# A change to a kernel

A Trainium2 kernel in Tile. Each change is traced through the code before it is run; then its result is given, and at the end why.

## The inputs

From the reference program:

~~~python
D_MODEL = 1024
BATCH = 1
SEQ = 1024
DEPTH = 2
ROPE_THETA = 10000.0
QBLOCK = 128
NORM_EPS = 1e-6
NEG_INF = -1e30
MLA_HEADS = 8
MLA_Q_LORA = 384
MLA_KV_LORA = 256
MLA_NOPE = 64
MLA_ROPE = 32
MLA_V = 64
SWA_HEADS = 8
SWA_KV_HEADS = 2
SWA_HD = 64
SWA_WINDOW = 128
DIFF_HEADS = 4
DIFF_HD = 64
FOX_HEADS = 8
FOX_HD = 64
FORGET_BIAS_MEAN = 3.0
EVEN_WIDTH = MLA_HEADS * MLA_V + SWA_HEADS * SWA_HD
ODD_WIDTH = DIFF_HEADS * 2 * DIFF_HD + FOX_HEADS * FOX_HD
EVEN_SPLITS = [MLA_Q_LORA, MLA_KV_LORA, MLA_ROPE, SWA_HEADS * SWA_HD,
               SWA_KV_HEADS * SWA_HD, SWA_KV_HEADS * SWA_HD, EVEN_WIDTH]
ODD_SPLITS = [DIFF_HEADS * 2 * DIFF_HD, DIFF_HEADS * 2 * DIFF_HD, DIFF_HEADS * 2 * DIFF_HD,
              FOX_HEADS * FOX_HD, FOX_HEADS * FOX_HD, FOX_HEADS * FOX_HD, FOX_HEADS, ODD_WIDTH]
EVEN_IN = sum(EVEN_SPLITS)
ODD_IN = sum(ODD_SPLITS)
kernel_name = 'hybrid_mla_swa_diff_fox_block'
_drawn_inputs = setup_inputs
def setup_inputs(seed: int = 0) -> dict:
    key = jax.random.key(seed)
    ks = jax.random.split(key, 20)
    n_even = (DEPTH + 1) // 2
    n_odd = DEPTH // 2
    def nrm(k, shape, std):
        return std * jax.random.normal(k, shape, jnp.float32)
    return {
        'x': nrm(ks[0], (BATCH, SEQ, D_MODEL), 1.0),
        'c': nrm(ks[1], (BATCH, D_MODEL), 1.0),
        'w_ada': nrm(ks[2], (DEPTH, D_MODEL, 3 * D_MODEL), 0.5 * D_MODEL ** -0.5),
        'b_ada': nrm(ks[3], (DEPTH, 3 * D_MODEL), 0.01),
        'g_pre': 1.0 + nrm(ks[4], (DEPTH, D_MODEL), 0.02),
        'g_post': 1.0 + nrm(ks[5], (DEPTH, D_MODEL), 0.02),
        'ev_w_in': nrm(ks[6], (n_even, D_MODEL, EVEN_IN), D_MODEL ** -0.5),
        'ev_q_norm': 1.0 + nrm(ks[7], (n_even, MLA_Q_LORA), 0.02),
        'ev_kv_norm': 1.0 + nrm(ks[8], (n_even, MLA_KV_LORA), 0.02),
        'ev_w_uq': nrm(ks[9], (n_even, MLA_Q_LORA, MLA_HEADS * (MLA_NOPE + MLA_ROPE)), MLA_Q_LORA ** -0.5),
        'ev_w_ukv': nrm(ks[10], (n_even, MLA_KV_LORA, MLA_HEADS * (MLA_NOPE + MLA_V)), MLA_KV_LORA ** -0.5),
        'ev_sinks': nrm(ks[11], (n_even, SWA_HEADS), 0.5),
        'ev_w_out': nrm(ks[12], (n_even, EVEN_WIDTH, D_MODEL), EVEN_WIDTH ** -0.5),
        'od_w_in': nrm(ks[13], (n_odd, D_MODEL, ODD_IN), D_MODEL ** -0.5),
        'od_forget_bias': FORGET_BIAS_MEAN + nrm(ks[14], (n_odd, FOX_HEADS), 0.5),
        'od_lambda': nrm(ks[15], (n_odd, 4, DIFF_HD), 0.1),
        'od_subln': 1.0 + nrm(ks[16], (n_odd, 2 * DIFF_HD), 0.02),
        'od_w_out': nrm(ks[17], (n_odd, ODD_WIDTH, D_MODEL), ODD_WIDTH ** -0.5),
    }
def setup_inputs(seed=0):
    import zlib
    import numpy as np
    out = dict(_drawn_inputs(seed))
    spreads = {}
    factors = {'b_ada': 3.006,
     'g_pre': 5.278,
     'g_post': 6.526,
     'ev_q_norm': 8.0,
     'ev_kv_norm': 8.0,
     'ev_sinks': 8.0,
     'od_subln': 8.0}
    for name, (base, spread) in spreads.items():
        noise = np.random.default_rng([zlib.crc32(name.encode()), seed]).standard_normal(out[name].shape)
        drawn = base * np.exp(spread * noise) if base else spread * noise
        out[name] = __import__('jax').numpy.asarray(drawn.astype(out[name].dtype))
    for name, factor in factors.items():
        out[name] = (out[name] * factor).astype(out[name].dtype)
    return out
~~~

## The kernel

This version passes the check below. Parts that the changes do not touch are left out, as marked.

~~~python
import math
from contextlib import ExitStack
import numpy as np
import concourse.bass as bass
import concourse.tile as tile
from concourse import mybir
from concourse._compat import with_exitstack
F32 = mybir.dt.float32
F32R = mybir.dt.float32r
I32 = mybir.dt.int32
BF16 = mybir.dt.bfloat16
AF = mybir.ActivationFunctionType
ALU = mybir.AluOpType
PSUM = bass.MemoryType.PSUM
DRAM = bass.MemoryType.DRAM
NEG = -1.0e30
BIG = 3.0e38
EPS = 1e-6
C = 512
LAM_INIT = 0.8 - 0.6 * math.exp(-0.3 * 1)
# ... lines 21 to 27 stand in the diff
        self.sb = ctx.enter_context(tc.tile_pool(name="sb", bufs=1))
        self.ps = ctx.enter_context(tc.tile_pool(name="ps", bufs=1, space=PSUM))
        self.dr = ctx.enter_context(tc.tile_pool(name="dr", bufs=1, space=DRAM))
        self.sb2 = None
        self.BUFS = dict(self.BUFS)
        self.n = 0
        d = lambda name, shape: self.dr.tile(shape, F32, name=name, tag=name)
        self.x1d = d("x1d", [2, 128, 8, C])
        self.ogd = d("ogd", [2, 8, 2, 128, C])
# ... lines 37 to 44 left out
    EARLY = ("h", "wr", "wh", "wl", "t", "x8", "sm", "qk", "g")
    PE = mybir.EngineType.PE
    def t(self, tag, shape, dt=F32, bufs=None, pool=None):
        self.n += 1
        pool = pool or (self.sb if tag in self.EARLY else self.sb2)
        return pool.tile(shape, dt, name=f"{tag}_{self.n}", tag=tag, bufs=bufs or self.BUFS[tag])
    def tmp(self):
        return self.t("t", [128, C])
    def hl(self, tag):
# ... lines 54 to 60 stand in the diff
    def small(self, n=1):
        return self.t("sm", [128, 4])[:, :n]
    def split(self, hi, lo, src, lo_eng=None):
# ... lines 64 to 99 stand in the diff
                    p = self.bank(dense)[:m, :cols]
                    for kc in range(nk):
                        self.kstep(p, w, k0 + kc, src[ch][kc], kc == 0, kc == nk - 1)
                        yield 0.65 * cols / C
                        if kc == 1 and late:
                            late.pop(0)()
                    f = use(ch, p)
                    if f:
                        late.append(f)
            if mark and mark(n):
                yield ("mark", mark(n))
        for f in late:
            f()
    def squares(self, tiles):
        nc = self.nc
        for i, t in enumerate(tiles):
# ... lines 116 to 119 left out
            else:
                nc.vector.tensor_tensor(out=acc, in0=acc, in1=s, op=ALU.add)
        return acc
    def rstd(self, s, n):
        nc = self.nc
        nb = s.shape[-1] // 128
        p = self.psum("pt")
        for b in range(nb):
            nc.tensor.matmul(p[:, b:b + 1], s[:, b * 128:b * 128 + 128], self.ones, start=True, stop=True)
        v, w, y = (self.small(nb) for _ in range(3))
        nc.vector.tensor_scalar(v, p[:, :nb], 1.0 / n, EPS, op0=ALU.mult, op1=ALU.add)
        nc.vector.tensor_scalar(y.bitcast(I32), v.bitcast(I32), -0.5, 1597463007.0, op0=ALU.mult, op1=ALU.add)
        for _ in range(3):
            nc.vector.scalar_tensor_tensor(out=w, in0=v, scalar=-0.5, in1=y, op0=ALU.mult, op1=ALU.mult)
            nc.vector.tensor_tensor(out=w, in0=w, in1=y, op=ALU.mult)
            nc.vector.scalar_tensor_tensor(out=y, in0=w, scalar=1.5, in1=y, op0=ALU.add, op1=ALU.mult)
        r = self.psum("pt")[:, :nb * 128]
# ... lines 137 to 140 left out
    def setup(self):
        nc, I = self.nc, self.I
        self.vecs = self.const("vecs", [128, I["vecs"].shape[1]])
        nc.sync.dma_start(self.vecs, I["vecs"])
# ... lines 145 to 150 left out
        nc.scalar.activation(th, self.v_c, AF.Tanh, scale=0.5)
        nc.vector.tensor_scalar(th, th, 0.5, 0.5, op0=ALU.mult, op1=ALU.add)
# ... lines 153 to 156 left out
        nc.sync.dma_start(self.ident, I["ident"])
    def setup2(self):
        nc, I = self.nc, self.I
        tri = self.tmp()
        nc.sync.dma_start(tri[:, :256], I["masks"])
        self.mask = self.const("mask", [128, 1024], BF16)
        nc.vector.memset(self.mask[:, :896], 0.0)
        nc.vector.tensor_copy(self.mask[:, 896:], tri[:, 128:256])
# ... lines 165 to 171 left out
        nc.sync.dma_start(lp[:, :256], I["lam"])
        l2 = self.t("sm8", [128, 8], bufs=1, pool=self.sb)
        for i in range(2):
# ... lines 175 to 177 left out
            nc.vector.tensor_reduce(out=l2[:, i:i + 1], in_=pr, axis=mybir.AxisListType.X, op=ALU.add)
        nc.scalar.activation(l2[:, 0:2], l2[:, 0:2], AF.Exp)
        self.nlam = self.const("nlam", [128, 1])
        nc.vector.scalar_tensor_tensor(out=self.nlam, in0=l2[:, 1:2], scalar=-LAM_INIT, in1=l2[:, 0:1],
                                       op0=ALU.add, op1=ALU.subtract)
# ... lines 183 to 186 left out
        nc.sync.dma_start(self.rc, I["rc"])
        nc.sync.dma_start(self.rs, I["rs"])
    def ada(self, l, w, tiles, a, raw, quick=False, direct=8):
        nc = self.nc
        n = 128 * len(tiles)
        a = a[:, :n]
        rest = []
        for kc in range(8):
            r = raw()[:, :n]
            nc.sync.dma_start(r, w(kc))
            if kc >= direct:
                rest.append(r)
            elif kc and (quick or quick is None and kc % 2):
                nc.vector.scalar_tensor_tensor(out=a, in0=r, scalar=self.sc[:, kc:kc + 1], in1=a,
                                               op0=ALU.mult, op1=ALU.add)
            else:
                nc.scalar.activation(r if kc else a, r, AF.Copy, scale=self.sc[:, kc:kc + 1])
                if kc:
                    nc.gpsimd.tensor_tensor(out=a, in0=a, in1=r, op=ALU.add)
            yield 1.0
        with self.tc.high_priority(offset=60 if quick else 0):
            self.mod_tiles(l, tiles, a, rest, direct)
    def mod_tiles(self, l, tiles, a, rest, direct):
        nc = self.nc
        p = self.psum("pt")
        for j in range(len(tiles)):
            parts = [(r, self.sc[:, direct + i:direct + i + 1]) for i, r in enumerate(rest)] + [(a, self.ones)]
            for i, (r, f) in enumerate(parts):
                nc.tensor.matmul(p[:, j:j + 1], r[:, j * 128:j * 128 + 128], f, start=(i == 0), stop=(i == len(parts) - 1))
        runs = []
        for j, t in enumerate(tiles):
            if runs and t == runs[-1][1] + runs[-1][2] and t % 8:
                runs[-1][2] += 1
            else:
                runs.append([j, t, 1])
        for j, t, n in runs:
            m = self.mod[l][:, t:t + n]
            nc.vector.tensor_tensor(out=m, in0=p[:, j:j + n], in1=self.v_bada[:, l * 24 + t:l * 24 + t + n], op=ALU.add)
            if t // 8 == 1:
                nc.vector.scalar_tensor_tensor(out=m, in0=m, scalar=1.0, in1=self.v_gpre[:, l * 8 + t - 8:l * 8 + t - 8 + n],
                                               op0=ALU.add, op1=ALU.mult)
            elif t // 8 == 2:
# ... lines 229 to 239 stand in the diff
        nc.vector.scalar_tensor_tensor(out=x, in0=x, scalar=a, in1=r, op0=ALU.mult, op1=ALU.mult)
        hi, lo = self.hl("h")
        if kc % 2:
            nc.scalar.activation(x, x, AF.Identity, bias=b)
            self.split(hi, lo, x, nc.gpsimd)
        else:
            nc.scalar.activation(hi, x, AF.Identity, bias=b)
            nc.vector.scalar_tensor_tensor(out=lo, in0=x, scalar=b, in1=hi.bitcast(F32),
                                           op0=ALU.add, op1=ALU.subtract)
        return hi, lo
    def rope(self, p, ch):
        nc = self.nc
        cs = slice(ch * C, ch * C + C)
# ... lines 253 to 259 left out
        nc.vector.tensor_tensor(out=z, in0=z, in1=s, op=ALU.add)
        return z
    def gate(self, p, dst):
        nc = self.nc
        th = self.tmp()
        nc.scalar.activation(th, p, AF.Tanh, scale=0.5)
        nc.vector.scalar_tensor_tensor(out=dst, in0=th, scalar=1.0, in1=p, op0=ALU.add, op1=ALU.mult)
# ... lines 267 to 273 stand in the diff
        return z
    def turn_tokens(self, z):
        nc = self.nc
        pt = self.psum("pt")
        for i in range(4):
            nc.tensor.transpose(pt[:, i * 128:i * 128 + 128], z[:, i * 128:i * 128 + 128], self.ident)
        return pt
    def v_split(self, src, ch, V, heads, eng):
        nc = self.nc
        src = src.rearrange("p (b h d) -> p b h d", b=4, h=heads)
        hi = V[:, ch * 4:ch * 4 + 4, :, 0, :]
        lo = V[:, ch * 4:ch * 4 + 4, :, 1, :]
        for h in range(heads):
            self.split(hi[:, :, h], lo[:, :, h], src[:, :, h], eng)
    @staticmethod
    def rows(hh):
        return slice(64 * hh, 64 * hh + 64), slice(64 - 64 * hh, 128 - 64 * hh)
    def stack_q(self, src):
        nc = self.nc
        out = []
        for hh in range(2):
            r, s = self.rows(hh)
            Q = self.t("qk", [128, C], F32R)
            nc.scalar.activation(Q[r], src[r], AF.Copy)
            nc.vector.tensor_tensor(out=Q[s], in0=src[r], in1=Q[r].bitcast(F32), op=ALU.subtract)
            out.append((Q, Q[r]))
        return out
    def stack_k(self, src):
        nc = self.nc
        out = []
        L = self.t("qk", [128, C], F32R)
        for hh in range(2):
            r, s = self.rows(hh)
            K = self.t("qk", [128, C], F32R)
            nc.scalar.activation(K[r], src[r], AF.Copy)
            nc.sync.dma_start(K[s].bitcast(F32), K[r].bitcast(F32))
            nc.vector.tensor_tensor(out=L[r], in0=src[r], in1=K[r].bitcast(F32), op=ALU.subtract)
            out.append((K, L[r]))
        return out
    def scores(self, qs, ks, i, keys, S, causal=False):
# ... lines 314 to 318 left out
        while k0 < k1:
            e = min(k1, (k0 // 4 + 1) * 4)
            w = (e - k0) * 128
            s = slice((k0 % 4) * 128, (k0 % 4) * 128 + w)
            dst = S[:, o:o + w]
            more = causal and e == k1
            for n, (a, k) in enumerate(zip(q, ks[k0 // 4])):
                nc.tensor.matmul(dst, a, k[:, s], start=(n == 0), stop=(n == len(q) - 1 and not more))
            o += w
            k0 = e
            if more:
                nc.tensor.matmul(S[:, o - 128:o], self.identb, self.mask[:, 896:], start=False, stop=True)
    def room(self, alloc, j, share=0):
        tiles = {}
        def get(e):
            k = 0 if j < share else e
            if k not in tiles:
                tiles[k] = alloc()
            return tiles[k][:, e * C:e * C + C] if j < share else tiles[k]
        return get
# ... lines 339 to 347 stand in the diff
        r = self.small()
        nc.vector.reciprocal(r, l)
        nc.vector.tensor_scalar(P[:, :n], P[:, :n], r, None, op0=ALU.mult)
    def turn(self, blocks):
        nc = self.nc
        pt = self.psum("pt")
        for n, b in enumerate(blocks):
            nc.tensor.transpose(pt[:, n * 128:n * 128 + 128], b, self.ident)
        w = 128 * len(blocks)
        hi, lo = self.t("pt_h", [128, C], F32R), self.t("pt_l", [128, C], F32R)
        self.split(hi[:, :w], lo[:, :w], pt[:, :w])
        return hi, lo
    def pv64(self, o, V, h, kb, hi, lo, cols, qcols, start, stop):
        nc = self.nc
        w = V[:, kb, h].rearrange("p a d -> p (a d)")
        nc.tensor.matmul(o[:, qcols], w, hi[:, cols], start=start, stop=False)
        nc.tensor.matmul(o[:, qcols], w, lo[:, cols], start=False, stop=stop)
    def pv128(self, o, V, h, kb, hi, lo, cols, qcols, start, stop):
        nc = self.nc
        nc.tensor.matmul(o[:, qcols], V[:, kb, 0, 0], hi[:, cols], start=start, stop=False)
        nc.tensor.matmul(o[:, qcols], V[:, kb, 0, 0], lo[:, cols], start=False, stop=False)
        nc.tensor.matmul(o[:, qcols], V[:, kb, 0, 1], hi[:, cols], start=False, stop=stop)
    def causal_groups(self, j, Ps, o, pv, cost, V, h):
        def group(g):
# ... lines 372 to 376 left out
            def acc(hl):
                hi, lo = hl
                pv(o(), V(), h, k0, hi, lo, slice(0, 256), slice(0, 256), g == 0, False)
                if last:
                    pv(o(), V(), h, k1, hi, lo, slice(256, 384), slice(128, 256), False, True)
                else:
                    pv(o(), V(), h, k1, hi, lo, slice(256, 512), slice(0, 256), False, False)
            return turn, 0.109 * n, acc, cost * n
        return [group(g) for g in range(j + 1)]
    def finish64(self, o, h, g, dst):
        nc = self.nc
        t = self.tmp()
        r = slice(64 * h, 64 * h + 64)
        q = slice(64 - 64 * h, 128 - 64 * h)
        nc.scalar.activation(t[r], o[q], AF.Copy)
        nc.vector.tensor_tensor(out=t[r], in0=o[r], in1=t[r], op=ALU.add)
        nc.gpsimd.tensor_tensor(out=t[r], in0=t[r], in1=g[r], op=ALU.mult)
        nc.sync.dma_start(dst[r], t[r])
    def causal_items(self, c, h, scores, cost, add, scale, V, done, unit):
# ... lines 396 to 402 stand in the diff
                scores(i, S)
                l, _ = self.soft(S, n, add(n), scale, P)
                self.normalise(P, l, n)
                Ps[e] = P
            def get(jj=j % 2):
                if not o:
                    o.append(self.psum("o"))
                return o[0][:, jj * 256:jj * 256 + 256]
            yield ([(lambda i=i, e=e, f=s_op: f(i, e), cost * (i + 1)) for e, i in enumerate((2 * j, 2 * j + 1))],
                   self.causal_groups(j, Ps, get, self.pv64, 0.109, V, h),
                   (lambda: done(o[0])) if j % 2 else None, 2, unit)
    def pipe(self, items):
# ... lines 415 to 418 left out
        def fetch():
            for x in items:
                if isinstance(x[0], str):
                    yield x
                else:
                    queue.append([list(x[0])] + list(x[1:]))
                    return
        yield from fetch()
# ... lines 427 to 430 left out
        while queue:
            cur = queue[0]
            G, unit = cur[1], cur[4]
            for gi, (turn, tc_, acc, ac) in enumerate(G):
                while len(queue) < cur[3] + 1:
                    n = len(queue)
                    yield from fetch()
# ... lines 438 to 441 left out
                while late:
                    f = late.pop(0)()
                    if f:
                        late.append(f)
                        break
                ahead = [q for q in queue[1:cur[3] + 1] if q[0]]
                n = sum(len(q[0]) for q in ahead)
                for _ in range(-(-n // max(1, len(G) - gi - 1))):
                    q = next(q for q in ahead if q[0])
# ... lines 451 to 453 left out
                if prev:
                    yield from prev()
                def prev(acc=acc, st=st, ac=ac * unit, end=cur[2] if gi == len(G) - 1 else None):
                    acc(st)
                    if end:
                        f = end()
                        if isinstance(f, tuple):
                            yield f
                        elif f:
                            late.append(f)
                    yield ac
            queue.pop(0)
        yield from prev()
        while late:
# ... lines 468 to 474 left out
    def load_v(self, n):
        V = self.t("v", [128, 8, 2, 2, 64], F32R)
        for ch in range(2):
# ... lines 478 to 481 left out
    def even_first(self, h, tables):
        nc, I = self.nc, self.I
        cn, kn = [[], []], [[], []]
        sq, rq, rk = {}, {}, {}
        def keep(i, n, g, dst, rs):
            def use(ch, p):
                hi, lo = self.hl("qk")
# ... lines 489 to 501 left out
        def kr(ch, p):
            mc, _ = tables
# ... lines 504 to 511 left out
        def qrope(w):
            def use(ch, p):
# ... lines 514 to 518 left out
                if w == 1:
# ... lines 520 to 526 left out
                    nc.vector.tensor_tensor(out=zb, in0=zb, in1=t0, op=ALU.add)
# ... lines 528 to 542 left out
        w, wl = I["wev"], I["wl"]
        hh = {0: h[0], 1: h[1]}
        full = lambda n, use: (w[n], 8, 128, [(0, 8, hh, use)])
        jobs = [full(10 + i, keep(i, 3, self.v_qn, cn, rq)) for i in range(3)]
        jobs += [full(13 + i, keep(i, 2, self.v_kvn, kn, rk)) for i in range(2)]
        jobs += [full(15, kr)]
        jobs += [self.gate_job(h, 16 + u, u) for u in range(2)]
        cc, kk = {0: cn[0], 1: cn[1]}, {0: kn[0], 1: kn[1]}
        jobs += [(I["wqr"], 6, 128, [(3 * i, 3, cc, qrope(i)) for i in range(2)])]
        for u in range(4):
            jobs += [(wl[u], 7, 128, [(0, 3, cc, to(self.qd[u], rq)), (3, 2, kk, to(self.kd[u], rk)), (5, 2, kk, v(u))])]
        return jobs
    def gate_job(self, h, wn, n):
# ... lines 556 to 559 left out
        return (self.I["wev"][wn], 8, 128, [(0, 8, {0: h[0], 1: h[1]}, use)])
    def load_latent(self, u, hh, c):
        nc = self.nc
        hd = 2 * u + hh
        cs = slice(c * C, c * C + C)
        out = []
        both = self.t("x8", [128, 1024])
        for n, parts in enumerate(([(0, 64, self.qd[u, 64 * hh:64 * hh + 64, cs])] +
                      [(64 + 16 * e, 80 + 16 * e, self.qrd[e, 16 * hd:16 * hd + 16, cs]) for e in range(2)],
                      [(0, 64, self.kd[u, 64 * hh:64 * hh + 64, cs]), (64, 96, self.krd[:, cs])])):
            raw = both[:, n * C:n * C + C]
            hi, lo = (t[:96] for t in self.hl("qk"))
            for a, b, d in parts:
                nc.sync.dma_start(raw[a:b], d)
            self.split(hi, lo, raw[:96], nc.gpsimd)
            out.append((hi, lo))
        (qh, ql), (kh, kl) = out
        return (qh, ql, qh), (kh, kh, kl)
    def latent_items(self):
        nxt = self.load_latent(0, 0, 0)
        Vn = self.load_v(0)
        for hd in range(8):
            u, hh = divmod(hd, 2)
            qs, ks = {}, {}
            if hh == 0:
                yield ("need", f"g{u}")
                V = Vn
                g = [self.load_gate(u, c) for c in range(2)]
            for c in range(2):
                qs[c], ks[c] = nxt
                if (hd, c) != (7, 1):
# ... lines 591 to 600 stand in the diff
        z = self.tmp()
        for a in (r, s):
            nc.sync.dma_start(z[a], self.wd[n, c, r])
        Z = self.t("qk", [128, C], F32R)
        nc.scalar.activation(Z, z, AF.Copy)
        nc.vector.tensor_tensor(out=lo[r] if lo is not None else Z[s], in0=z[s] if lo is None else z[r],
                                in1=(Z[s] if lo is None else Z[r]).bitcast(F32), op=ALU.subtract)
        return Z, (Z if lo is None else lo)[r]
    def window_items(self):
        yield ("need", "kv")
        ks = [[], []]
        for c in range(2):
            L = self.t("qk", [128, C], F32R)
            for hh in range(2):
                ks[hh].append(self.load_twice(0, c, hh, L))
        V = self.load_v(4)
# ... lines 617 to 619 left out
        nxt = self.load_twice(1, 0, 0, None)
        for n, (c, u, hh) in enumerate(order):
            q, gn = nxt, g
            yield self.window_item(u, c, hh, {c: q}, ks[hh], V, gn)
            if n + 1 < len(order):
# ... lines 625 to 628 left out
                nxt = self.load_twice(1 + u, c, hh, None)
    def window_item(self, u, c, hh, qs, ks, V, g):
# ... lines 631 to 634 left out
        def s_op():
            S = self.psum("S")
            P = self.t("p", [128, 1024])
            nm, l = self.small(4), self.small(4)
            parts = [(256 * n + (0 if c or n else 128), 256 * n + 256) for n in range(4)]
            for n, (a, b) in enumerate(parts):
                i = 4 * c + n
                self.scores(qs, ks, i, (max(i - 1, 0), i + 1), S=S[:, a:b])
            for n, (a, b) in enumerate(parts):
                nc.vector.tensor_tensor_reduce(out=S[:, a:b], in0=S[:, a:b], in1=self.smask[:, 256 - b + a:],
                                               scale=-SC64, scalar=nsink, op0=ALU.add, op1=ALU.min,
                                               accum_out=nm[:, n:n + 1])
            for n, (a, b) in enumerate(parts):
                nc.scalar.activation(P[:, a:b], S[:, a:b], AF.Exp, bias=nm[:, n:n + 1], scale=-1.0,
                                     accum_out=l[:, n:n + 1])
            e, rr = self.small(4), self.small(4)
            nc.scalar.activation(e, nm, AF.Exp, bias=sink)
            nc.vector.tensor_tensor(out=l, in0=l, in1=e, op=ALU.add)
            nc.vector.reciprocal(rr, l)
            for n, (a, b) in enumerate(parts):
                nc.vector.tensor_scalar(P[:, a:b], P[:, a:b], rr[:, n:n + 1], None, op0=ALU.mult)
            st["P"] = P
        def group(jj):
            j = 2 * c + jj
            def turn():
                b = lambda n: st["P"][:, (4 * jj + n) * 128:(4 * jj + n) * 128 + 128]
                return self.turn([b(1), b(2), b(3)] + ([b(0)] if j else []))
            def acc(hl):
                hi, lo = hl
                if jj == 0:
                    st["o"] = self.psum("o")
                o = st["o"][:, jj * 256:jj * 256 + 256]
                self.pv64(o, V, hh, 2 * j, hi, lo, slice(0, 256), slice(0, 256), True, False)
# ... lines 668 to 671 left out
        def done():
            self.finish64(st["o"], hh, g, self.ogd[0, 4 + u, c])
            return ("mark", "window0") if (u, hh, c) == (3, 1, 0) else None
        return [(s_op, 0.9)], [group(0), group(1)], done, 2, (1 / 21 if c else 1 / 130)
    def odd_unit(self, u, h):
        nc, I = self.nc, self.I
# ... lines 678 to 684 left out
        def qk(name):
# ... lines 686 to 688 left out
        def v(ch, p):
            if ch == 0:
                st["V"] = self.t("v", [128, 8, heads, 2, 128 // heads], F32R)
            z, V = self.copied(p), st["V"]
# ... lines 693 to 698 left out
        first = (0, 4, 8, 24) if diff else (12, 16, 20, 28)
        jobs = [lambda chs, f=f, use=use: (I["wod"][f + e], 8, 128, [(0, 8, {c: h[c] for c in chs}, use)])
                for f, use in zip(first, (qk("q"), qk("k"), v, g))]
        return jobs, lambda: (self.diff_items if diff else self.forget_items)(u, st)
    def diff_items(self, u, st):
        nc = self.nc
        for c in range(2):
            o = []
            for j in (2 * c, 2 * c + 1):
                Ps, maps = {}, {}
                S_, P_ = ([self.room(f, j) for _ in range(2)]
                          for f in (lambda: self.psum("S"), lambda: self.t("p", [128, 1024])))
                def s_op(e, i, m, Ps=Ps, maps=maps, S_=S_, P_=P_):
                    n = 128 * (i + 1)
                    S, P = S_[m](e), P_[m](e)
                    self.scores([a[m] for a in st["q"][:i // 4 + 1]], [a[m] for a in st["k"][:i // 4 + 1]], i, (0, i + 1),
                                S=S)
                    l, _ = self.soft(S, n, self.mask[:, 1024 - n:], SC64, P)
# ... lines 717 to 731 left out
                def done(c=c, o=o):
                    z, s = self.tmp(), self.tmp()
                    nc.scalar.activation(z, o[0], AF.Copy)
                    nc.scalar.activation(s, z, AF.Square)
                    def later():
                        r = self.rstd(s, 128)
                        nc.vector.scalar_tensor_tensor(out=z, in0=z, scalar=self.subl, in1=r, op0=ALU.mult, op1=ALU.mult)
                        nc.gpsimd.tensor_tensor(out=z, in0=z, in1=st["g"][c], op=ALU.mult)
                        nc.sync.dma_start(self.ogd[1, u, c], z)
                    return later
                yield ([(lambda e=e, i=i, m=m, f=s_op: f(e, i, m), 0.108 * (i + 1))
                        for e, i in enumerate((2 * j, 2 * j + 1)) for m in range(2)],
                       self.causal_groups(j, Ps, get, self.pv128, 0.162, lambda: st["V"], 0),
                       done if j % 2 else None, 1, 1 / 17.5)
    def forget_sums(self, h):
# ... lines 747 to 749 left out
        def use(ch, p):
            z, a, f = self.tmp()[:8], self.tmp()[:8], self.tmp()[:8]
            nc.scalar.activation(z, p, AF.Identity, bias=self.v_fb[:8])
            nc.scalar.activation(a, z, AF.Abs)
            nc.scalar.activation(a, a, AF.Tanh, scale=0.5)
            nc.vector.tensor_scalar(a, a, 0.5, 0.5, op0=ALU.mult, op1=ALU.add)
            nc.scalar.activation(a, a, AF.Ln)
            nc.vector.scalar_tensor_tensor(out=z, in0=z, scalar=0.0, in1=a, op0=ALU.min, op1=ALU.add)
            nc.vector.memset(a, 1.0)
            nc.vector.tensor_tensor_scan(f, a, z, 0.0 if ch == 0 else last, op0=ALU.mult, op1=ALU.add)
# ... lines 760 to 763 left out
        return (self.I["wff"], 8, 8, [(0, 8, {0: h[0], 1: h[1]}, use)])
    def forget_items(self, u, st):
        nc = self.nc
        fb = []
        for hh in range(2):
            t = self.t("x8", [128, 1024])
            hd = 2 * (u - 4) + hh
            nc.sync.dma_start(t, self.fd[hd:hd + 1, :].to_broadcast([128, 1024]))
            fb.append(t)
        for c in range(2):
            for hh in range(2):
                def scores(i, S, hh=hh):
                    self.scores([a[hh] for a in st["q"][:i // 4 + 1]], [a[hh] for a in st["k"][:i // 4 + 1]], i,
                                (0, i + 1), causal=True, S=S)
                def done(o, c=c, hh=hh):
                    self.finish64(o, hh, st["g"][c], self.ogd[1, u, c])
                    return ("mark", "odd0") if (u, c, hh) == (7, 0, 1) else None
                yield from self.causal_items(c, hh, scores, 0.108, lambda n, f=fb[hh]: f[:, :n], SC64, lambda: st["V"], done,
                                             1 / 23)
    def odd_items(self, units):
        for u, (_, make) in enumerate(units):
            yield ("need", f"u{u}")
            yield from make()
            yield ("mark", f"a{u}")
    def mix_out(self, l, ch, dense, needs={}, parts=1):
# ... lines 789 to 791 left out
        def raws(u):
            if ch == 0:
                z = self.t("h", [128, C])
            elif l == 0 or u < 4:
                tag, n = ("x8", 2) if l == 0 else ("v", 4)
# ... lines 797 to 801 left out
            nc.sync.dma_start(z, self.ogd[l, u, ch])
            return z
        for u in range(8):
            if u in needs:
                yield ("need", needs[u])
            hi, lo = self.hl("h")
            self.split(hi, lo, raws(u))
# ... lines 809 to 818 stand in the diff
            return kept[ft]
        for part in range(parts):
            ys = {}
            acc = self.t("qk", [128, C])[:, :n]
            cols = slice(part * n, part * n + n)
            order = range(8)[::-1 if part else 1]
            def use(i, p, ys=ys, acc=acc, order=order):
                y = self.t("qk", [128, C])[:, :n]
                nc.scalar.activation(y, p, AF.Copy, scale=self.mod[l][:, 16 + i:17 + i])
                s = self.tmp()[:, :n] if ys else acc
                nc.scalar.activation(s, p, AF.Square, scale=0.5)
                if ys:
                    (nc.vector if dense or len(ys) == 7 else nc.gpsimd).tensor_tensor(out=acc, in0=acc, in1=s, op=ALU.add)
# ... lines 832 to 850 stand in the diff
        return ys
    @staticmethod
    def drain(g):
        for _ in g:
            pass
    @staticmethod
    def weave(main, fill):
        marks = set()
        side = [[main, 0.0], [fill, 0.0]]
        def step(k):
            x = next(side[k][0], None)
            if x is None:
# ... lines 863 to 865 left out
            elif x[0] == "mark":
                marks.add(x[1])
            else:
                while x[1] not in marks:
                    assert side[1 - k][0] is not None, x
                    step(1 - k)
        while side[0][0] or side[1][0]:
            live = [k for k in range(2) if side[k][0]]
            step(min(live, key=lambda k: side[k][1]))
    @staticmethod
    def scaled(g, f):
# ... lines 877 to 889 stand in the diff
        self.mod = [self.const(f"mod{l}", [128, 24]) for l in range(2)]
        h = [[], []]
        tables = []
        first = self.even_first(h, tables)
        self.outs = {}
        with self.tc.tile_pool(name="early", bufs=1) as early:
            xs = [[], []]
            def load_x(ch):
                for kc in range(8):
                    x = self.t("t" if (ch, kc) == (1, 7) else "h", [128, C])
                    nc.sync.dma_start(x, I["x"][ch, :, kc])
                    xs[ch].append(x)
            raw = lambda: self.t("raw", [128, C], bufs=10, pool=early)
# ... lines 903 to 905 left out
            K = 5
            done = [0] * K
            for q in range(4):
# ... lines 909 to 912 left out
                self.drain(self.ada(0, lambda kc: I["wadaa"][q, kc], tiles, self.t("acc", [128, C], bufs=2, pool=early), raw, True, (8, 8, 8, 8)[q]))
                for j in first[len(ws):min(K, 2 * q + 2)]:
                    ws.append(self.weight(j[0], 8, 128, early if len(ws) > 1 else None))
                    banks.append(self.bank(True))
                with self.tc.high_priority(offset=60):
                    for kc in (2 * q, 2 * q + 1):
                        h[0].append(self.pre_norm(0, kc, xs[0][kc], r))
                for n, (w, p) in enumerate(zip(ws, banks)):
                    for k in range(done[n], 2 * q + 2):
                        self.kstep(p, w, k, h[0][k], k == 0, k == 7)
                    done[n] = 2 * q + 2
            for name in ("mc", "ms"):
                tables.append(self.t("x8", [128, 1024]))
                nc.sync.dma_start(tables[-1], I[name])
            late = [first[n][3][0][3](0, banks[n]) for n in range(K)]
            for kc in range(8):
                h[1].append(self.pre_norm(0, kc, xs[1][kc], r1))
            for n in range(K):
                p = self.bank(True)
                for k in range(8):
                    self.kstep(p, ws[n], k, h[1][k], k == 0, k == 7)
                late.append(first[n][3][0][3](1, p))
            for f in late:
                if f:
                    f()
            self.setup2()
# ... lines 939 to 945 stand in the diff
            return use
        def v(ch, p):
            z = self.copied(p)
            return lambda: self.spill(self.turn_tokens(z), self.vd[4, ch])
        hh = {0: h[0], 1: h[1]}
        full = lambda n, use: (I["wev"][n], 8, 128, [(0, 8, hh, use)])
        def fill():
            yield ("mark", "g0")
            yield ("mark", "g1")
            jobs = [(full(1, v), None), (full(0, ropes(0)), "kv"), (self.gate_job(h, 18, 2), "g2")]
            for u in range(4):
# ... lines 957 to 965 stand in the diff
            for x in self.latent_items():
                yield x
                if isinstance(x[0], str):
                    continue
                n += 1
                if n >= 16 and n % 2 == 0 and n < 32:
# ... lines 972 to 975 left out
            yield from win
        self.weave(self.pipe(main()), fill())
        h = [[], []]
        def to_odd(ch):
            ys = self.residual(0, ch, 0, 1, I["x"], self.x1d)
            r = self.copied(self.rstd(self.squares(ys), 1024))
            for kc, y in enumerate(ys):
                h[ch].append(self.pre_norm(1, kc, y, r))
        second = self.mix_out(0, 1, True)
        next(second)
        to_odd(0)
        self.drain(second)
        to_odd(1)
        units = [self.odd_unit(u, h) for u in range(8)]
        units[3][0].append(lambda chs: self.forget_sums(h))
        j0, j1 = units[0][0], units[1][0]
        self.drain(self.project([j([0]) for j in j0 + j1], dense=True))
        self.drain(self.project([j([1]) for j in j0], dense=True))
        def fill_odd():
            yield ("mark", "u0")
            for u in range(1, 8):
                if u > 1:
                    yield ("need", f"a{u - 2}")
                jobs = [j([0, 1]) for j in units[u][0]]
                if u == 1:
                    jobs = [j([1]) for j in j1]
                yield from self.scaled(self.project(jobs), 1 / (0.65 * sum(len(j[3][0][2]) * 8 for j in jobs)))
                yield ("mark", f"u{u}")
            yield from self.scaled(self.mix_out(1, 0, False, {0: "a6", 7: "odd0"}), 1 / 41.6)
        self.weave(self.pipe(self.odd_items(units)), fill_odd())
        second = self.mix_out(1, 1, True, parts=2)
# ... lines 1007 to 1013 stand in the diff
                self.residual(1, 1, part, 2, self.x1d, self.out)
VECS = [("c", 8), ("bada", 48), ("gpre", 16), ("gpost", 16), ("qn", 3), ("kvn", 2), ("subln", 1), ("fb", 1),
        ("sinks", 8)]
@with_exitstack
def trunk_kernel(ctx: ExitStack, tc: tile.TileContext, I, out):
    Trunk(ctx, tc, I, out).run()
def _tiles(w, cols):
    K = w.shape[0]
    w = w[:, cols].reshape(K // 128, 128, len(cols) // 128, 128)
# ... lines 1023 to 1030 left out
def _layout(i):
# ... lines 1032 to 1037 left out
    out["wadab"] = np.stack([wada[0, :, :, 2], wada[1, :, :, 0], wada[1, :, :, 1], wada[1, :, :, 2]])
    out["wadab"] = np.ascontiguousarray(out["wadab"].reshape(4, 8, 128, 2, 512).transpose(0, 3, 1, 2, 4)).reshape(8, 8, 128, 512)
# ... lines 1040 to 1049 left out
    out["vecs"] = np.ascontiguousarray(np.concatenate([vec[n] for n, _ in VECS], axis=1))
    r = np.arange
    ab, ba = np.concatenate([r(640, 656), r(656, 672)]), np.concatenate([r(656, 672), r(640, 656)])
    pair = r(512).reshape(2, 4, 64).transpose(1, 0, 2).ravel()
    cols = np.concatenate([r(1184, 1312), r(1312, 1440), 672 + pair, 1440 + 512 + pair,
                           r(0, 384), r(384, 640), ab, ab, ab, ba, r(1440, 1440 + 512)])
    out["wev"] = _tiles(np.asarray(i["ev_w_in"])[0], cols)
# ... lines 1057 to 1061 left out
    out["wl"] = np.concatenate([uq[:4], ukv[:4], ukv[4:]], axis=2)
# ... lines 1063 to 1066 left out
    wo = np.asarray(i["ev_w_out"])[0][np.concatenate([r(512), 512 + pair])]
# ... lines 1068 to 1095 left out
~~~

## The check

Each version is built for the chip and then run in the instruction-level simulator with its race detector on. The run must end, and the outputs must be finite and agree with the reference within bounds. A version can fail by a data race, a semaphore race, a deadlock, NaN or inf, wrong values, a read of memory that it has not written, or a refusal by the build. The simulator fills memory that was never written with NaN and refuses most reads of bytes that still belong to an earlier tile. Tile gives a tile its slot at its first write; tiles of one tag take their slots in the order in which the code first writes them, while other ready work may be reordered; a deadlock over slots is found when the kernel is built. The race detector takes semaphore waits and drains, with what follows from them, as order. Queue order serves between TensorE's matmuls and transposes, except in the row-tile case below; on another engine it does not order a compute instruction's write after an earlier compute instruction's read, whatever the distance. It also counts as data races, when nothing orders them, two engines on one PSUM bank and 32-partition quadrant, reads included; two matmuls from different row tiles of one tiling mode into one bank and quadrant; and two Pool instructions in which different Q7 cores both read or both write the same 16 partitions, the cores being counted from each operand's start partition. A wait on an engine's compute instruction covers its earlier compute instructions. Most reads of SBUF or PSUM bytes last written under another tensor's name are refused, padding included.

## Change 1, to the kernel above

~~~diff
--- before.py
+++ after.py
@@ -21,7 +21,7 @@
 SC64 = 64 ** -0.5
 SC96 = 96 ** -0.5
 class Trunk:
-    BUFS = dict(h=32, wr=2, wh=2, wl=2, ad=2, wx=6, qk=20, v=2, p=5, pt_h=2, pt_l=2, g=4, t=8, x8=2, sm=24)
+    BUFS = dict(h=32, wr=2, wh=2, wl=2, wx=6, qk=20, v=2, p=5, pt_h=2, pt_l=2, g=4, t=8, x8=2, sm=24)
     def __init__(self, ctx, tc, I, out):
         self.tc, self.nc, self.I, self.out = tc, tc.nc, I, out
         self.ctx = ctx
@@ -54,7 +54,7 @@
         return self.t(tag, [128, C], F32R), self.t(tag, [128, C], F32R)
     def const(self, name, shape, dt=F32):
         return self.sb.tile(shape, dt, name=name, tag=name, bufs=1)
-    PS = dict(S=2, pt=1, pj=2, o=1)
+    PS = dict(S=1, pt=2, pj=2, o=2)
     def psum(self, tag):
         self.n += 1
         return self.ps.tile([128, 1024 if tag == "S" else C], F32, name=f"{tag}_{self.n}", tag=tag, bufs=self.PS[tag])
@@ -64,36 +64,44 @@
         nc = self.nc
         nc.scalar.activation(hi, src, AF.Copy)
         (lo_eng or nc.vector).tensor_tensor(out=lo, in0=src, in1=hi.bitcast(F32), op=ALU.subtract)
-    def weight(self, ap, nk, m=128, pool=None):
-        nc = self.nc
-        tags = ("wh", "wl") if pool is None else ("wx", "wx")
+    def weight(self, ap, nk, m=128, pool=None, tags=None, eng=None):
+        nc = self.nc
+        tags = tags or (("wh", "wl") if pool is None else ("wx", "wx"))
         hi, lo = (self.t(g, [128, 8, 128], F32R, pool=pool) for g in tags)
         raw = self.t("wr", [128, 8, 128])[:, :nk, :m]
         nc.sync.dma_start(raw, ap)
-        self.split(hi[:, :nk, :m], lo[:, :nk, :m], raw, nc.gpsimd)
+        for k in range(0, nk, 4):
+            s = slice(k, min(nk, k + 4))
+            self.split(hi[:, s, :m], lo[:, s, :m], raw[:, s], eng or nc.gpsimd)
         return hi, lo
     def bank(self, dense):
         if not dense:
             return self.psum("pj")
-        self.turn_of = (self.turn_of + 1) % 3
+        self.turn_of = (self.turn_of + 1) % 5
         if self.turn_of == 0:
             self.pair = self.psum("S")
-        return self.psum("pj") if self.turn_of == 2 else self.pair[:, self.turn_of * C:self.turn_of * C + C]
-    turn_of = 2
+        if self.turn_of < 2:
+            return self.pair[:, self.turn_of * C:self.turn_of * C + C]
+        return self.psum("o" if self.turn_of == 3 else "pj")
+    turn_of = -1
     def kstep(self, p, w, k, h, first, last):
         nc = self.nc
         nc.tensor.matmul(p, w[0][:, k, :p.shape[0]], h[0], start=first, stop=False)
         nc.tensor.matmul(p, w[0][:, k, :p.shape[0]], h[1], start=False, stop=False)
         nc.tensor.matmul(p, w[1][:, k, :p.shape[0]], h[0], start=False, stop=last)
-    def project(self, jobs, dense=False, mark=None, load=None):
+    def project(self, jobs, dense=False, mark=None, load=None, deep=0):
         jobs = list(jobs)
-        load = load or (lambda j: self.weight(j[0], j[1], j[2]))
-        nxt = load(jobs[0])
+        self.turn_of = -1
+        load = load or (lambda j, tags: self.weight(j[0], j[1], j[2], tags=tags))
+        ready = []
+        def ahead(n):
+            while len(ready) <= min(n, len(jobs) - 1):
+                k = len(ready)
+                ready.append(load(jobs[k], ("p", "p") if deep and k % 2 else None))
         late = []
         for n, (_, _, m, parts, *_) in enumerate(jobs):
-            w = nxt
-            if n + 1 < len(jobs):
-                nxt = load(jobs[n + 1])
+            ahead(n + 1 + deep)
+            w = ready[n]
             for k0, nk, src, use in parts:
                 for ch in src:
                     cols = src[ch][0][0].shape[-1]
@@ -229,11 +237,13 @@
                 g = self.v_gpost[:, l * 8 + t - 16:l * 8 + t - 16 + n]
                 nc.vector.scalar_tensor_tensor(out=m, in0=m, scalar=0.5, in1=g, op0=ALU.mult, op1=ALU.mult)
     def ada_behind(self):
-        slot = lambda: self.t("ad", [128, C])
+        ring, sums = self.t("v", [128, 4, C]), self.t("p", [128, 2, C])
+        raws = (ring[:, i % 4] for i in range(64))
         for n in range(8):
             l, lo = ((0, 16), (1, 0), (1, 8), (1, 16))[n // 2]
             lo += 4 * (n % 2)
-            yield from self.ada(l, lambda kc: self.I["wadab"][n, kc], range(lo, lo + 4), slot(), slot, True)
+            yield from self.ada(l, lambda kc: self.I["wadab"][n, kc], range(lo, lo + 4), sums[:, n % 2],
+                                lambda: next(raws), True)
     def pre_norm(self, l, kc, x, r):
         nc = self.nc
         b, a = self.mod[l][:, kc:kc + 1], self.mod[l][:, 8 + kc:9 + kc]
@@ -267,7 +277,7 @@
     def spill(self, src, dst):
         z = self.tmp()
         self.nc.scalar.activation(z, src, AF.Copy)
-        self.nc.sync.dma_start(dst, z)
+        self.nc.scalar.dma_start(dst, z)
     def copied(self, p, z=None):
         z = self.tmp()[:, :p.shape[-1]] if z is None else z
         self.nc.scalar.activation(z, p, AF.Copy)
@@ -339,9 +349,9 @@
     def soft(self, S, n, add, scale, P, init=BIG):
         nc = self.nc
         nm, l = self.small(), self.small()
-        nc.vector.tensor_tensor_reduce(out=S[:, :n], in0=S[:, :n], in1=add, scale=-scale, scalar=init,
+        nc.vector.tensor_tensor_reduce(out=P[:, :n], in0=S[:, :n], in1=add, scale=-scale, scalar=init,
                                        op0=ALU.add, op1=ALU.min, accum_out=nm)
-        nc.scalar.activation(P[:, :n], S[:, :n], AF.Exp, bias=nm, scale=-1.0, accum_out=l)
+        nc.scalar.activation(P[:, :n], P[:, :n], AF.Exp, bias=nm, scale=-1.0, accum_out=l)
         return l, nm
     def normalise(self, P, l, n):
         nc = self.nc
@@ -396,7 +406,7 @@
         o = []
         for j in (2 * c, 2 * c + 1):
             Ps = {}
-            S_, P_ = self.room(lambda: self.psum("S"), j), self.room(lambda: self.t("p", [128, 1024]), j, 2)
+            S_, P_ = self.room(lambda: self.psum("S"), j, 2), self.room(lambda: self.t("p", [128, 1024]), j, 2)
             def s_op(i, e, Ps=Ps, S_=S_, P_=P_):
                 n = 128 * (i + 1)
                 S, P = S_(e), P_(e)
@@ -591,10 +601,11 @@
                     nxt = self.load_latent(*divmod(hd + c, 2), 1 - c)
                 if c and hh and hd < 7:
                     Vn = self.load_v(u + 1)
+                def done(o, u=u, c=c, hh=hh, g=g):
+                    self.finish64(o, hh, g[c], self.ogd[0, u, c])
+                    return ("mark", f"latent{u}") if hh and c == 0 else None
                 yield from self.causal_items(c, hh, lambda i, S, q=qs, k=ks: self.scores(q, k, i, (0, i + 1), S=S), 0.162,
-                                             lambda n: self.mask[:, 1024 - n:], SC96, lambda V=V: V,
-                                             lambda o, u=u, c=c, hh=hh, g=g: self.finish64(o, hh, g[c], self.ogd[0, u, c]),
-                                             1 / 130)
+                                             lambda n: self.mask[:, 1024 - n:], SC96, lambda V=V: V, done, 1 / 130)
     def load_twice(self, n, c, hh, lo):
         nc = self.nc
         r, s = self.rows(hh)
@@ -809,10 +820,10 @@
             src.append((hi, lo))
         n = C // parts
         kept = {}
-        def load(j):
+        def load(j, tags):
             ft = j[4]
             if ft not in kept:
-                w = self.weight(j[0], 8, 128, self.end if parts > 1 and 2 <= ft < 7 else None)
+                w = self.weight(j[0], 8, 128, self.end if parts > 1 and (2 <= ft < 7 or part) else None, tags, nc.vector if parts > 1 else nc.gpsimd)
                 if parts == 1 or ft < 2:
                     return w
                 kept[ft] = w
@@ -832,19 +843,22 @@
                 ys[i] = y
             part_src = [(hi[:, cols], lo[:, cols]) for hi, lo in src]
             yield from self.project([(self.I["wout"][l, ft], 8, 128, [(0, 8, {ft: part_src}, use)], ft) for ft in order],
-                                    dense, load=load)
+                                    dense, load=load, deep=int(dense and l == 0))
             self.outs[l, ch, part] = [ys[ft] for ft in range(8)], acc
     def residual(self, l, ch, part, parts, xin, xout):
         nc = self.nc
         ys, acc = self.outs[l, ch, part]
         n = C // parts
         cols = slice(part * n, part * n + n)
+        tag, w = ("x8", 1024) if l == 0 else ("h", C)
+        m = w // n
         r = self.copied(self.rstd(acc, 1024))
         for ft, y in enumerate(ys):
-            if ft % 2 == 0:
-                xx = self.t("x8", [128, 1024])[:, :2 * n].rearrange("p (a t) -> p a t", a=2)
-                nc.sync.dma_start(xx, xin[ch, :, ft:ft + 2, cols])
-            x = xx[:, ft % 2]
+            at = ft % m
+            if at == 0:
+                xx = self.t(tag, [128, m * n]).rearrange("p (a t) -> p a t", t=n)
+                nc.sync.dma_start(xx, xin[ch, :, ft:ft + m, cols])
+            x = xx[:, at]
             nc.vector.tensor_tensor(out=y, in0=y, in1=r, op=ALU.mult)
             (nc.gpsimd if ft % 2 else nc.vector).tensor_tensor(out=y, in0=y, in1=x, op=ALU.add)
             nc.sync.dma_start(xout[ch, :, ft, cols], y)
@@ -877,13 +891,14 @@
         for x in g:
             yield x * f if isinstance(x, float) else x
     @staticmethod
-    def both(a, b, every):
+    def both(a, b, rate):
         n = 0
         for c in a:
             yield c
-            n += 1
-            if n % every == 0:
+            n += rate
+            while n >= 1:
                 next(b, None)
+                n -= 1
     def run(self):
         nc, I = self.nc, self.I
         self.setup()
@@ -939,7 +954,8 @@
         ctx = ExitStack()
         self.sb2 = ctx.enter_context(self.tc.tile_pool(name="sb2", bufs=1))
         behind = self.ada_behind()
-        self.drain(self.both(self.project(first[K:], dense=True), behind, 6))
+        self.drain(self.both(self.project(first[K:], dense=True, deep=1), behind, 0.56))
+        self.drain(behind)
         def ropes(n):
             def use(ch, p):
                 nc.sync.dma_start(self.wd[n, ch], self.rope(p, ch))
@@ -957,9 +973,8 @@
                 jobs += [(full(2 + u, ropes(1 + u)), None), (self.gate_job(h, 6 + u, 4 + u), f"q{u}")]
                 if u == 0:
                     jobs.append((self.gate_job(h, 19, 3), "g3"))
-            yield from self.scaled(self.both(self.project([j for j, _ in jobs], mark=lambda n: jobs[n][1]), behind, 3), 1 / 125)
-            self.drain(behind)
-            yield from self.scaled(self.mix_out(0, 0, False, {4: "window0"}), 1 / 41.6)
+            yield from self.scaled(self.project([j for j, _ in jobs], mark=lambda n: jobs[n][1]), 1 / 135)
+            yield from self.scaled(self.mix_out(0, 0, False, {0: "latent0", 1: "latent1", 2: "latent2", 3: "latent3", 4: "window0"}), 1 / 41.6)
         def main():
             n = 0
             win = self.window_items()
@@ -1007,7 +1022,7 @@
         next(second)
         ctx.close()
         with self.tc.tile_pool(name="end", bufs=1) as self.end:
-            self.BUFS["wx"] = 10
+            self.BUFS["wx"] = 12
             self.residual(1, 0, 0, 1, self.x1d, self.out)
             self.drain(second)
             for part in range(2):
~~~

### Trace

**Step 1. The hunks.**
- `BUFS`: tag `ad` is dropped.
- `PS`: S 2→1, pt 1→2, o 1→2.
- `weight`: gains `tags` and `eng`, and splits in chunks of four k.
- `bank`: a cycle of five over S half, S half, pj, o, pj.
- `project`: resets `turn_of`; a `ready` list replaces `nxt`; `deep` puts odd jobs in tag `p`.
- `ada_behind`: its buffers come from one `v` tile and one `p` tile.
- `spill`: the DMA is issued from ACT.
- `soft`: the reduce writes P, and Exp runs in place on P.
- `causal_items`: S is shared for j<2.
- `latent_items`: `done` returns marks.
- `mix_out`: new `load`, `part` in the pool choice, `deep` when dense and l==0.
- `residual`: tag `h` for l==1, new `m`.
- `both`: takes a rate; `behind` is drained before the attention phase.
- `fill`: new needs. `end`: `wx`=12.

**Step 2. Space.** An S tile is 1024 fp32, which is two banks. PSUM is now 2+2+2+2 = 8 banks and was 4+1+2+1 = 8, matching the eight 2 KiB banks the Trainium skill gives for PSUM.

In SBUF, `sb2` shows v 16384 + p 20480 + pt_h 4096 + pt_l 4096 = 45056 bytes; with `ad` it was 49152. The `end` pool is 12×4096 = 49152 bytes and opens after `ctx.close()`. The passing version held 49152 bytes of `sb2` on top of the same `sb`, so `end` fits. Its `early` pool holds raw 20480 + acc 4096 + wx 24576 = 49152 too.

**Step 3. `bank` in the first phase.** `turn_of` starts at -1. The K=5 channel-0 banks are S[0], S[1], pj1, o1, pj2. The channel-1 banks are S2, S2, pj3, o2, pj4. S2 needs S1 released, pj3 needs job 2's reader, and pj4 needs job 4's.

Could a deferred function, run after all channel-1 matmuls, still read an old bank and close a cycle? The old cycle of three gave S,S,pj,S,S, then pj,S,S,pj,S. It already reused the banks of jobs 0 and 1, then 2, then 3 and 4 before the deferred functions ran. The build found no deadlock, so those functions close no cycle through these banks. The bodies of `keep` are left out, but this reuse is no wider.

**Step 4. `project` ordering.** `ahead(n + 1 + deep)` with deep=0 loads jobs 0 and 1 at n=0, as before.

For `first[K:]` there are eight jobs and deep=1. At n=0, jobs 0 and 2 go to wh/wl and job 1 to p,p. At n=1, job 3 goes to p,p. At n=2, job 4 takes job 0's wh slot, free after job 0's matmuls. At n=3, job 5 takes p slots.

The p tiles are: job 1 two, `sums` one, job 3 two, making 5. Job 5 reuses job 1's pair, whose matmuls came at n=1. At n=5, job 7 reuses job 3's. None of these waits on the end of `behind`, so no slot cycle forms. Each p weight is 4096 bytes, the size of a P tile.

**Step 5. Weight chunks.** For nk=7 the slices are 0:4 and 4:7; for nk=6, 0:4 and 4:6. `raw` is already cut to `[:, :nk, :m]`, so `raw[:, s]` matches `hi[:, s, :m]`. `kstep` reads only k below nk. Nothing unwritten is read.

**Step 6. `ada_behind`.** `ring` is 4×512 fp32 = 8192 bytes, the size of a v tile. `next(raws)` is called 8×8 = 64 times, exactly the generator's length. `sums[:, n % 2]` is first written by the kc=0 activation before the vector accumulate reads it. Reuse of a ring quarter or a sum half is within one tile, so Tile's access history supplies the waits.

`both` sees 16+32+12+56 = 116 project yields. At 0.56 that is about 64 pulls; `next(b, None)` tolerates an excess, and `drain(behind)` finishes the last `mod_tiles`. The v and p slots are then free for attention.

**Step 7. `soft`.** The reduce reads S in PSUM and the mask or forget row in SBUF, and writes fp32 SBUF. That is one PSUM input, within the limit the Trainium skill states for VectorE. Exp then reads P on ACT after a cross-engine wait from Tile. Nothing printed reads S afterwards.

Can the reduce, waiting for a P slot, hold the single S forever? P slots are released by `turn`, which needs pt, pt_h, pt_l and P. The accumulation needs V and o. None needs S, and other ready work can pass the waiting reduce. Formerly Exp waited on the same P slots in the same tag order.

**Step 8. Shared S.** For j=0, n is 128 and 256; for j=1, 384 and 512. Half e starts at column 512e, a whole bank. The two halves' `start` flags clear different banks, and PE filling bank 1 does not touch the bank DVE reads. For j=2, n is 640 and 768 and each e has its own S tile. The pipe exhausts one item's s_ops before the next item's, so another S never falls between e=0 and e=1. `diff_items` has share 0 and takes S afresh each time.

**Step 9. Marks.** `done` for hh=1, c=0 returns `latent{u}`; `pipe` yields tuples from `end()`. By then both heads' c=0 stores to `ogd[0,u,0]` have been traced, so the loads in `mix_out(0,0)` are traced after the writes. While fill waits, main's needs g, kv and q are already marked by the jobs preceding `mix_out`. The assertion in `weave` therefore holds.

**Step 10. Last phase.** `next(second)` for l=1 stops at the first kstep, having loaded ft 0 and 1 with part 0, so `self.end` is not evaluated early.

Part 0 puts ft 2..6 in ten wx tiles and ft 7 in wh/wl, kept. Part 1 runs 7 down to 0: ft 1 takes wx 11 and 12; ft 0, loaded at n=6, reuses two slots of ft 2..6, whose matmuls ended by n=5.

The l=0 `second` with deep=1 uses p in `sb2`, still open, after all P tiles are spent.

**Step 11. `residual`.** For l=1, parts=1: m=1, tile 512. For parts=2: m=2, n=256, and the view is `[128, 2, 256]`, matching `xin[ch, :, ft:ft+2, cols]`. For l=0, m=2 as before. The h tag has 32 slots; 16 hold the live sources, and those of `mix_out(1,0)` are released, so these tiles find slots.

**Step 12. `spill`.** A plain DMA from ACT is HWDGE-legal, and the later `vd` reads remain tracked by Tile.

**Step 13. Weighing.** No step produced a fault. The riskiest new access is the reduce into P with only one S tile; `turn` releases P without needing S, which closes it. Left-out bodies leave some doubt over slot cycles. The forecast is that the version passes.

Verdict before the run: it passes the check (chance of passing: 84 in 100).

### Result

The version passed the check.

## Why change 1 passed

A near version produced NaN or inf:

~~~text
NonfiniteError: ogd_64 has 32768 nan elements, 50%
~~~

From that version to this one:

~~~diff
--- before.py
+++ after.py
@@ -602,8 +602,9 @@
                 if c and hh and hd < 7:
                     Vn = self.load_v(u + 1)
+                def done(o, u=u, c=c, hh=hh, g=g):
+                    self.finish64(o, hh, g[c], self.ogd[0, u, c])
+                    return ("mark", f"latent{u}") if hh and c == 0 else None
                 yield from self.causal_items(c, hh, lambda i, S, q=qs, k=ks: self.scores(q, k, i, (0, i + 1), S=S), 0.162,
-                                             lambda n: self.mask[:, 1024 - n:], SC96, lambda V=V: V,
-                                             lambda o, u=u, c=c, hh=hh, g=g: self.finish64(o, hh, g[c], self.ogd[0, u, c]),
-                                             1 / 130)
+                                             lambda n: self.mask[:, 1024 - n:], SC96, lambda V=V: V, done, 1 / 130)
     def load_twice(self, n, c, hh, lo):
         nc = self.nc
@@ -974,5 +975,5 @@
                     jobs.append((self.gate_job(h, 19, 3), "g3"))
             yield from self.scaled(self.project([j for j, _ in jobs], mark=lambda n: jobs[n][1]), 1 / 135)
-            yield from self.scaled(self.mix_out(0, 0, False, {4: "window0"}), 1 / 41.6)
+            yield from self.scaled(self.mix_out(0, 0, False, {0: "latent0", 1: "latent1", 2: "latent2", 3: "latent3", 4: "window0"}), 1 / 41.6)
         def main():
             n = 0
~~~

The place most likely to break is `mix_out(0, 0, ...)`, which loads `self.ogd[l, u, ch]` while the latent heads are still storing to it. Tile orders a DRAM load only behind stores already traced, so program order decides the case. Both generators are interleaved by `weave` on summed costs, which carry no data dependence.

The change paces fill at `1 / 135`. Its twelve jobs cost 12×16×0.65 = 124.8, so `mix_out` is reached at about 0.92. In the earlier passing kernel, `1 / 125` gave about 1.0, and for units 0 to 3 nothing printed but that pacing held the loads back; the only named wait was `{4: "window0"}`.

Now `{0: "latent0", ... 3: "latent3", ...}` makes the load wait for a mark. `done` returns it after `finish64` when `hh and c == 0`, and hh=0, c=0 was traced before.

The near version lacks both lines. Its 32768 NaN are half of 65536 = 128×512, one `ogd[l, u, ch]` slice. `finish64` stores 64 rows, so one head's half was likely still unwritten. The message names no unit; unit 3, whose second head is last, is the likely one.

The rule is from the code, with Tile tracking dependences by access history.

On a chip. No chip run of this version is shown, and a pass in the simulator leaves that open.

The trace in hindsight. Step 9 decided it: the mark follows the store of the second head, and both heads' c=0 stores "have been traced" before the load. Step 13 instead called the single-S reduce the riskiest access; the near version shows that the `ogd` order was the one that broke. The recounts agree: 45056 and 49152 bytes, 8 banks, 116 yields and 64 pulls, twelve `wx` tiles. Step 3 rested on the left-out body of `keep`, and step 7 on left-out lines of the turn code. The pass settles both doubts about slot cycles for this build, since such a cycle is found while building.

To carry over. When a change repaces two woven generators that meet through a DRAM buffer, check that each load is traced after every store of its tile by a named mark, not only by the cost fractions.
